# A change to a kernel

A Trainium2 kernel in Tile. Each change is traced through the code before it is run; then its result is given, and at the end why.

## The inputs

From the reference program:

~~~python
D_MODEL = 1024
BATCH = 1
SEQ = 2048
DEPTH = 1
GRID_W = 64
N_HEADS = 8
N_KV_HEADS = 2
HEAD_DIM = 64
GQA_GROUP = N_HEADS // N_KV_HEADS
ATTN_WIDTH = N_HEADS * HEAD_DIM
KV_WIDTH = N_KV_HEADS * HEAD_DIM
LRU_WIDTH = D_MODEL - ATTN_WIDTH
LRU_BLOCKS = 8
LRU_BLOCK = LRU_WIDTH // LRU_BLOCKS
LRU_C = 8.0
LRU_CONV_W = 4
D_FF = 3 * D_MODEL
FFN_CONV_W = 3
Q_BLOCK = 128
ROPE_THETA = 10000.0
EPS = 1e-6
IN_WIDTH = ATTN_WIDTH + 2 * KV_WIDTH + 2 * LRU_WIDTH
kernel_name = "hymba_attn_rglru_convffn_encoder"
_drawn_inputs = setup_inputs
def setup_inputs(seed: int = 0) -> dict:
    key = jax.random.key(seed)
    ks = jax.random.split(key, 32)
    f32 = jnp.float32
    def nrm(k, shape, scale):
        return jax.random.normal(k, shape, f32) * scale
    def gain(k, shape):
        return 1.0 + 0.02 * jax.random.normal(k, shape, f32)
    def lam_init(k):
        u = jax.random.uniform(k, (DEPTH, LRU_WIDTH), f32, 0.9, 0.999)
        a = u ** (1.0 / LRU_C)
        return jnp.log(a) - jnp.log1p(-a)
    L = DEPTH
    return {
        "x": jax.random.normal(ks[0], (BATCH, SEQ, D_MODEL), f32),
        "norm1_g": gain(ks[1], (L, D_MODEL)),
        "w_in": nrm(ks[2], (L, D_MODEL, IN_WIDTH), D_MODEL ** -0.5),
        "q_norm_g": gain(ks[3], (L, HEAD_DIM)),
        "k_norm_g": gain(ks[4], (L, HEAD_DIM)),
        "lru_conv_w": nrm(ks[5], (L, LRU_CONV_W, LRU_WIDTH), LRU_CONV_W ** -0.5),
        "lru_conv_b": nrm(ks[6], (L, LRU_WIDTH), 0.01),
        "wa_f": nrm(ks[7], (L, LRU_BLOCKS, LRU_BLOCK, LRU_BLOCK), LRU_BLOCK ** -0.5),
        "ba_f": nrm(ks[8], (L, LRU_BLOCKS, LRU_BLOCK), 0.01),
        "wx_f": nrm(ks[9], (L, LRU_BLOCKS, LRU_BLOCK, LRU_BLOCK), LRU_BLOCK ** -0.5),
        "bx_f": nrm(ks[10], (L, LRU_BLOCKS, LRU_BLOCK), 0.01),
        "lam_f": lam_init(ks[11]),
        "wa_b": nrm(ks[12], (L, LRU_BLOCKS, LRU_BLOCK, LRU_BLOCK), LRU_BLOCK ** -0.5),
        "ba_b": nrm(ks[13], (L, LRU_BLOCKS, LRU_BLOCK), 0.01),
        "wx_b": nrm(ks[14], (L, LRU_BLOCKS, LRU_BLOCK, LRU_BLOCK), LRU_BLOCK ** -0.5),
        "bx_b": nrm(ks[15], (L, LRU_BLOCKS, LRU_BLOCK), 0.01),
        "lam_b": lam_init(ks[16]),
        "w_out": nrm(ks[17], (L, D_MODEL, D_MODEL), D_MODEL ** -0.5),
        "norm2_g": gain(ks[18], (L, D_MODEL)),
        "w_up": nrm(ks[19], (L, D_MODEL, 2 * D_FF), D_MODEL ** -0.5),
        "up_conv_w": nrm(ks[20], (L, FFN_CONV_W, 2 * D_FF), FFN_CONV_W ** -0.5),
        "up_conv_b": nrm(ks[21], (L, 2 * D_FF), 0.01),
        "w_down": nrm(ks[22], (L, D_FF, D_MODEL), D_FF ** -0.5),
        "final_g": gain(ks[23], (D_MODEL,)),
    }
def setup_inputs(seed=0):
    import zlib
    import numpy as np
    out = dict(_drawn_inputs(seed))
    spreads = {}
    factors = {'norm1_g': 4.126,
     'q_norm_g': 8.0,
     'k_norm_g': 8.0,
     'ba_f': 43.027,
     'bx_f': 40.27,
     'ba_b': 47.772,
     'bx_b': 43.629,
     'norm2_g': 11.763,
     'up_conv_b': 22.38,
     'final_g': 8.447}
    for name, (base, spread) in spreads.items():
        noise = np.random.default_rng([zlib.crc32(name.encode()), seed]).standard_normal(out[name].shape)
        drawn = base * np.exp(spread * noise) if base else spread * noise
        out[name] = __import__('jax').numpy.asarray(drawn.astype(out[name].dtype))
    for name, factor in factors.items():
        out[name] = (out[name] * factor).astype(out[name].dtype)
    return out
~~~

## The kernel

This version passes the check below. Parts that the changes do not touch are left out, as marked.

~~~python
import math
from contextlib import ExitStack
import numpy as np
import concourse.bass as bass
import concourse.tile as tile
from concourse import mybir
from concourse._compat import with_exitstack
F32 = mybir.dt.float32
F32R = mybir.dt.float32r
BF16 = mybir.dt.bfloat16
I32 = mybir.dt.int32
AF = mybir.ActivationFunctionType
ALU = mybir.AluOpType
AX = mybir.AxisListType
PSUM = bass.MemoryType.PSUM
DRAM = bass.MemoryType.DRAM
S = 2048
D = 1024
KT = 8
NB = 4
# ... lines 21 to 23 left out
CT = 4
FT = 24
EPS = 1e-6
NU = NB * H
# ... lines 28 to 31 left out
def advance(g, n):
    for _ in range(n):
        next(g, None)
def tail_part(g, n):
    for _ in range(n):
        next(g, None)
        yield
def chain(*gens):
    for g in gens:
        yield from g
def run_all(*streams):
    live = [[g, 0, n] for g, n in streams if g is not None]
    while live:
        live.sort(key=lambda s: (s[1] + 1) / s[2])
        s = live[0]
        try:
            next(s[0])
# ... lines 49 to 51 left out
def weave(main, n, *sides):
    done = [0] * len(sides)
    for i in range(n):
        next(main, None)
        for j, (g, c, a, z) in enumerate(sides):
# ... lines 57 to 59 left out
    for _ in main:
        pass
@with_exitstack
def block_kernel(ctx, tc, x, g1, wqkv, wxy, qkg, rope, cw, cb, wg, bg, lam, w_out, g2,
                 w_up, ucw, ucb, w_down, gf, ident, out):
    nc = tc.nc
    ACT, DVE, POOL, PE, SP = nc.scalar, nc.vector, nc.gpsimd, nc.tensor, nc.sync
    def dma(out, in_, eng=SP):
        eng.dma_start(out=raw_bits(out), in_=raw_bits(in_))
    const = ctx.enter_context(tc.tile_pool(name="const", bufs=1))
    dram = ctx.enter_context(tc.tile_pool(name="dram", bufs=1, space=DRAM))
    q_d = [dram.tile([2, H * HD, 512], F32R, name=f"q_d{c}") for c in range(NB)]
    k_d = [dram.tile([2, 128, 512], F32R, name=f"k_d{c}") for c in range(NB)]
    v_d = [dram.tile([128, 4, KV, 128], F32R, name=f"v_d{c}") for c in range(NB)]
    lru_d = [dram.tile([128, 4, S], F32, name=f"lru_d{ct}") for ct in range(CT)]
    o_d = [dram.tile([4, 128, 512], F32, name=f"o_d{c}") for c in range(NB)]
    sig_d = dram.tile([NB * 4, 2, 512], F32, name="sig_d")
    rin_d = dram.tile([NB * 4, 2, 512], F32, name="rin_d")
    last_d = dram.tile([2, 192, 512], F32, name="last_d")
    mx_d = [dram.tile([1, 512], F32R, name=f"mx_d{i}") for i in range(2)]
# ... lines 80 to 85 stand in the diff
        y = pool.tile([128, n], F32, tag=f"{tag}y", name=f"{tag}y")
        t = pool.tile([128, n], F32, tag=f"{tag}t", name=f"{tag}t")
        DVE.tensor_scalar(v, ss, scale, EPS, ALU.mult, ALU.add)
        DVE.tensor_scalar(t.bitcast(I32), v.bitcast(I32), 1, None, ALU.arith_shift_right)
        DVE.tensor_scalar(y.bitcast(I32), t.bitcast(I32), -1, 0x5F3759DF, ALU.mult, ALU.add)
        for _ in range(3):
            newton(v, y, t)
        return y
    def inv_sqrt(pool, ss, n, scale, tag):
        v = pool.tile([128, n], F32, tag=f"{tag}v", name=f"{tag}v")
        y = pool.tile([128, n], F32, tag=f"{tag}y", name=f"{tag}y")
        t = pool.tile([128, n], F32, tag=f"{tag}t", name=f"{tag}t")
        ACT.activation(out=y, in_=ss, func=AF.Sqrt, scale=scale, bias=eps_s)
        DVE.tensor_scalar(v, ss, scale, EPS, ALU.mult, ALU.add)
        DVE.reciprocal(out=y, in_=y)
        newton(v, y, t)
        return y
    def newton(v, y, t):
        DVE.tensor_tensor(out=t, in0=y, in1=y, op=ALU.mult)
        DVE.scalar_tensor_tensor(out=t, in0=t, scalar=-0.5, in1=v, op0=ALU.mult, op1=ALU.mult)
        DVE.scalar_tensor_tensor(out=y, in0=t, scalar=1.5, in1=y, op0=ALU.add, op1=ALU.mult)
    def split(hi, lo, src, e_hi, e_lo):
        if e_hi is ACT:
            ACT.activation(out=hi, in_=src, func=AF.Copy)
        elif e_hi is POOL:
            POOL.tensor_scalar(hi, src, 1.0, 1.0, ALU.mult, ALU.mult)
        else:
            DVE.tensor_copy(hi, src)
        e_lo.tensor_tensor(out=lo, in0=src, in1=f32(hi), op=ALU.subtract)
    def transposed_split(ps_pool, src, g, dst, on_dve):
        for k in range(KT):
            tp = ps_pool.tile([128, 512], F32, tag="tp", name="tp")
            for r in range(4):
                PE.transpose(tp[:, r * 128:(r + 1) * 128], src[r][:, k * 128:(k + 1) * 128], idn)
            hi, lo, done = dst(k)
            if k not in on_dve:
                ACT.activation(out=hi, in_=tp, func=AF.Copy, scale=g[:, k:k + 1])
            else:
                DVE.tensor_scalar(hi, tp, g[:, k:k + 1], None, ALU.mult)
            DVE.scalar_tensor_tensor(out=lo, in0=tp, scalar=g[:, k:k + 1], in1=f32(hi), op0=ALU.mult, op1=ALU.subtract)
# ... lines 126 to 128 left out
    with tc.manual_schedule():
        idn = const.tile([128, 128], F32, name="idn")
        g1_s = const.tile([128, KT], F32, name="g1_s")
        g2_s = const.tile([128, KT], F32, name="g2_s")
        eps_s = const.tile([128, 1], F32, name="eps_s")
        rstd1 = const.tile([128, 16], F32, name="rstd1")
        def opener(stack, side="left"):
            def pool(name, bufs, **kw):
                return stack.enter_context(tc.tile_pool(name=name, bufs=bufs, side=side, **kw))
            return pool
        ph1 = ExitStack()
        pool = opener(ph1)
        hp = pool("hp", 9)
        xp = pool("xp", 4)
        ps_t = pool("ps_t", 2, space=PSUM)
        ps_m = pool("ps_m", 4, space=PSUM)
        phr = ExitStack()
        pool = opener(phr, "right")
        ps_g = pool("ps_g", 2, space=PSUM)
# ... lines 148 to 151 left out
        rawp = pool("b_raw", 2)
        phy = ExitStack()
        wyp = opener(phy, "right")("b_wy", 1)
        xt, hT = {}, {}
        def load_x(b):
            xt[b] = []
            for r in range(4):
                t = xp.tile([128, D], F32, tag="x", name="x_t")
                dma(out=t, in_=x[(b * 4 + r) * 128:(b * 4 + r + 1) * 128, :])
                xt[b].append(t)
        def inv_rms0():
            for r in range(4):
                y = rstd1[:, r:r + 1]
                ss = t2p.tile([128, 2], F32, tag="ss", name="ss")
                junk = t2p.tile([128, D], BF16, tag="gy", name="junk")
                ACT.activation(out=junk, in_=xt[0][r], func=AF.Square, accum_out=ss[:, 0:1])
                ACT.activation(out=y, in_=ss[:, 0:1], func=AF.Sqrt, scale=1.0 / D, bias=eps_s)
                DVE.reciprocal(out=y, in_=y)
                DVE.tensor_scalar(xt[0][r], xt[0][r], y, 1.0, ALU.mult, ALU.mult)
        def prep(b, first, eng):
            for r0 in (0, 2):
                if first:
                    ss = t2p.tile([128, 2], F32, tag="ss", name="ss")
                    for r in (r0, r0 + 1):
                        junk = t2p.tile([128, D], BF16, tag="gy", name="junk")
                        ACT.activation(out=junk, in_=xt[b][r], func=AF.Square, accum_out=ss[:, r - r0:r - r0 + 1])
                        yield
                    y = rsqrt(t2p, ss, 2, 1.0 / D, "r2")
                    DVE.tensor_copy(rstd1[:, b * 4 + r0:b * 4 + r0 + 2], y)
                for r in (r0, r0 + 1):
                    y = rstd1[:, b * 4 + r:b * 4 + r + 1]
                    if eng is ACT:
                        ACT.activation(out=xt[b][r], in_=xt[b][r], func=AF.Copy, scale=y)
                    else:
                        eng.tensor_scalar(xt[b][r], xt[b][r], y, 1.0, ALU.mult, ALU.mult)
                    yield
        def trans(b, after, on_dve=()):
# ... lines 189 to 261 left out
        def lru_conv(s, e, b, ct):
# ... lines 263 to 265 left out
            src = lambda j: xr[b, ct][:, o + j - 2:o + j - 2 + n]
# ... lines 267 to 344 left out
        def lru_of(b):
            todo = [(s, e, {}) for s, e in pieces[b]]
            while todo:
                s, e, xcs = todo.pop(0)
                ahead = None
                if todo:
                    s2, e2, xcs2 = todo[0]
# ... lines 352 to 360 left out
        def load_w(ct):
            wp = wxp if ct < CT else wyp
            if ct in (2, 3):
                raw = [gyp.tile([128, 512], F32, tag="gy", name="raw").rearrange("p (a b) -> p a b", b=128)
                       for _ in range(2)]
                for j in range(2):
                    dma(out=raw[j], in_=wxy[ct][:, j * 4:j * 4 + 4, :])
            else:
                t = rawp.tile([128, KT, 128], F32, tag="raw", name="raw")
                dma(out=t, in_=wxy[ct])
                raw = [t[:, 0:4], t[:, 4:8]]
            hi = wp.tile([128, KT, 128], F32R, name=f"wx_hi{ct}")
            lo = wp.tile([128, KT, 128], F32R, name=f"wx_lo{ct}")
            wx[ct] = hi, lo
            return raw
        def split_w(ct, raw, e_hi=POOL, e_lo=POOL):
# ... lines 377 to 380 left out
        def project(b, ct0):
            ps = {}
            def mm(i, k):
                if i not in ps:
                    ps[i] = ps_m.tile([128, 512], F32, tag="pm", name="pm")
                w_hi, w_lo = wx[ct0 + i]
# ... lines 387 to 441 left out
        raw = [load_w(0)]
        dma(out=idn, in_=ident)
        dma(out=g1_s, in_=g1)
        raw += [load_w(ct) for ct in (1, 2, 3)]
        for t, src in ((cw_s, cw), (cb_s, cb), (lam_s, lam), (bg_s, bg), (g2_s, g2)):
# ... lines 447 to 463 left out
        raws = []
        more = iter([(slice(k, k + 2), slice(0, 512)) for k in range(0, KT, 2)]
                    + [(slice(k, k + 4), slice(512, 768)) for k in range(0, KT, 4)])
        def load_raw():
            cut = next(more, None)
            if cut:
                w = cut[1].stop - cut[1].start
                raws.append(rawp.tile([128, 1024 // w, w], F32, tag="raw", name="raw"))
                dma(out=raws[-1], in_=wqkv[:, cut[0], cut[1]])
        for b in range(NB - 1):
# ... lines 474 to 476 left out
            side = lru_of(b)
# ... lines 478 to 493 left out
        with ExitStack() as ph:
            pool = opener(ph)
            wp = pool("a_w", 1)
# ... lines 497 to 631 left out
            def load_kv(b):
                cols = slice(b * 512, (b + 1) * 512)
# ... lines 634 to 645 left out
            rpool = opener(phk, "right")
# ... lines 647 to 748 left out
        def split_wo():
            for k in range(KT):
                raw = lp.tile([128, D], F32, tag="l", name="raw")
# ... lines 752 to 755 left out
                for j in range(4):
                    cols = slice(j * 256, j * 256 + 256)
# ... lines 758 to 764 left out
        def mix_parts(v):
            cols = slice(v * 256, (v + 1) * 256)
            def load(ct):
                t = lp.tile([128, 4, 256], F32, tag="l", name="l")
                dma(out=t, in_=lru_d[ct][:, :, cols])
                return t
# ... lines 771 to 873 left out
                    e = pool.tile([128, 512], F32, tag=f"a{half}", name="fa")
# ... lines 875 to 966 left out
        phb, pht, phs, phf = ExitStack(), ExitStack(), ExitStack(), ExitStack()
        pool = opener(phb)
        ops_.append(pool("d_o", 1))
        mlps[0] = pool("d_ml0", 1)
        mps[0] = pool("d_m0", 1)
        ps_m = pool("d_pm", 4, space=PSUM)
        rpool = opener(phf, "right")
        fkp = [rpool("e_f0", 1)]
        tbp = [rpool("e_b", 1)]
        tap = rpool("e_s", 1)
        rawp = rpool("e_raw", 3)
        phx = ExitStack()
        axp = opener(phx, "right")("e_ax", 1)
        rpool = opener(pht, "right")
        xp = rpool("d_x", 5)
        hs = rpool("d_hs", 4)
        sp_ = rpool("d_s", 2)
        ps_t = [opener(phs, "right")("d_pt", 4, space=PSUM)]
        NV = 2 * NB
        xt, x1t, sums = {}, {}, {}
        def load_x(n):
            if n >= 0:
                xt[n] = xp.tile([128, D], F32, tag="x", name="x_t")
                dma(out=xt[n], in_=x[n * 128:(n + 1) * 128, :])
        def emit_out(v):
            ss = sp_.tile([128, 2], F32, tag="ss", name="ss")
            x1t[v] = []
            for r in range(2):
                n0 = 2 * v + 1 - r
                rows = slice((1 - r) * 128, (2 - r) * 128)
                ps = [ps_m.tile([128, 512], F32, tag="po", name="po") for _ in range(2)]
                x1 = xt.pop(n0)
                for i in range(2):
                    n = 0
                    for k in (4, 5, 6, 7, 0, 1, 2, 3):
                        hi, lo = mix[v, k]
                        for lh, rh in ((hi, wo_hi), (hi, wo_lo), (lo, wo_hi)):
                            PE.matmul(ps[i], lhsT=lh[:, rows], rhs=rh[:, k, i * 512:(i + 1) * 512],
# ... lines 1005 to 1008 left out
                    cols = slice(i * 512, i * 512 + 512)
                    DVE.tensor_tensor(out=x1[:, cols], in0=ps[i], in1=x1[:, cols], op=ALU.add)
                junk = sp_.tile([128, D], BF16, tag="junk", name="junk")
                ACT.activation(out=junk, in_=x1, func=AF.Square, accum_out=ss[:, r:r + 1])
                dma(out=x1_d[n0 // 4][n0 % 4], in_=x1, eng=ACT)
                x1t[v].append(x1)
# ... lines 1015 to 1018 left out
        def scale_rows(v):
            y = inv_sqrt(sp_, sums.pop(v), 2, 1.0 / D, "r2")
            for r in range(2):
                ACT.activation(out=x1t[v][r], in_=x1t[v][r], func=AF.Copy, scale=y[:, r:r + 1])
        def finish_last():
            w = 3
            a, y, b, rr = (hs.tile([128, 512], F32, tag="st", name="fl") for _ in range(4))
            sc = sp_.tile([128, 8], F32, tag="sc", name="sc")
            dma(out=sc, in_=sig_d[w].rearrange("h (p q) -> (h p) q", q=8))
            for half in range(2):
                rows = slice(half * 64, half * 64 + 64)
                for i, t in enumerate((a, y, b)):
                    dma(out=t[rows], in_=last_d[half, i * 64:i * 64 + 64])
            yield
            DVE.reciprocal(out=sc, in_=sc)
            POOL.tensor_tensor(out=a, in0=a, in1=y, op=ALU.add)
            POOL.tensor_tensor(out=a, in0=a, in1=b, op=ALU.add)
# ... lines 1036 to 1038 left out
            for half in range(2):
                dma(out=rr[half * 64:half * 64 + 64], in_=rin_d[w, half:half + 1, :].to_broadcast([64, 512]))
            yield
            POOL.tensor_tensor(out=a, in0=a, in1=rr, op=ALU.mult)
            yield
            dma(out=o_d[0][3], in_=a)
        def emit_h2(v):
            src = x1t.pop(v)
            for k0 in range(0, KT, 2):
                tp = ps_t[-1].tile([128, 2, 256], F32, tag="tp", name="tp")
                for j in range(2):
                    for r in range(2):
                        PE.transpose(tp[:, j, (1 - r) * 128:(2 - r) * 128],
                                     src[r][:, (k0 + j) * 128:(k0 + j + 1) * 128], idn)
                t = hs.tile([128, 2, 256], F32, tag="st", name="st")
                ACT.activation(out=t[:, 0], in_=tp[:, 0], func=AF.Copy, scale=g2_s[:, k0:k0 + 1])
                DVE.tensor_scalar(t[:, 1], tp[:, 1], g2_s[:, k0 + 1:k0 + 2], None, ALU.mult)
# ... lines 1056 to 1061 stand in the diff
        def load_w(i):
# ... lines 1063 to 1068 stand in the diff
                raws[i].append(flat(raw))
                yield
        def load_b(h, k, n=0):
            got[h, k] = []
            for kk in (k, k + 4):
                for c in (2 * h, 2 * h + 1):
                    t = tbp[n].tile([128, 512], F32, tag=f"b{len(got[h, k])}", name="b")
                    dma(out=t, in_=h2_d[c][:, kk, :])
                    got[h, k].append(t)
                    yield
        ORDER = (0, 5, 2, 4, 3, 1, 6)
        t3s = {}
        def b_sums(h, k, eng):
            b11, b12, b21, b22 = got[h, k]
            t3 = t3s[h, k] = tbp[0].tile([128, 512], F32, tag="t3", name="t3")
            eng.tensor_tensor(out=t3, in0=b22, in1=b12, op=ALU.subtract)
            yield
            eng.tensor_tensor(out=b12, in0=b12, in1=b11, op=ALU.subtract)
            yield
        def form(j, k, src):
            t = fkp[k].tile([128, 2, 512], F32R, tag=f"f{j}{k}", name="fb")
            split(t[:, 0], t[:, 1], src, ACT, DVE)
            fb[j, k] = t
        def b_forms(h, k):
            if (h, k) not in t3s:
                for _ in b_sums(h, k, DVE):
                    pass
            b11, b12, b21, b22 = got.pop((h, k))
            t3 = t3s.pop((h, k))
            form(0, k, b11)
            yield
            form(5, k, b22)
            yield
            form(2, k, t3)
            DVE.tensor_tensor(out=b11, in0=t3, in1=b11, op=ALU.add)
            yield
            form(4, k, b21)
            yield
            form(3, k, b12)
            DVE.tensor_tensor(out=b21, in0=b21, in1=b11, op=ALU.subtract)
            yield
            form(1, k, b11)
            yield
            form(6, k, b21)
            yield
# ... lines 1114 to 1119 stand in the diff
            eng.tensor_tensor(out=s2, in0=s1, in1=a11, op=ALU.subtract)
            yield s2
            eng.tensor_tensor(out=a21, in0=a11, in1=a21, op=ALU.subtract)
            yield a21
            yield s1
            yield a12
            eng.tensor_tensor(out=s4, in0=a12, in1=s2, op=ALU.subtract)
            yield s4
            yield a22
        first = []
        def a_first():
            for j, src in enumerate(a_srcs(0)):
                t = axp.tile([128, 2, 128], F32R, tag=f"x{j}", name="ax")
                split(t[:, 0], t[:, 1], src[:, 0:128], ACT, DVE)
                first.append((src, t))
                yield
        for n in (15, 14):
            load_x(n)
        nxt = mix_parts(NV - 2)
        next(nxt)
        more = iter(())
        for v in range(NV - 1, -1, -1):
            out_ = emit_out(v)
            if v == NV - 2:
                last = finish_last()
            advance(nxt, 1)
            advance(out_, 1)
            if v == 2:
                more = chain(more, b_forms(1, 0))
            if v == 1:
                more = chain(load_b(1, 1), a_first(), b_sums(1, 1, POOL))
            advance(more, 2)
            advance(nxt, 1)
            run_all((tail_part(nxt, 4), 4), (tail_part(out_, 6), 6))
            if v < NV - 1:
                next(last, None)
            h2_ = emit_h2(v + 1) if v + 1 < NV else iter(())
            advance(nxt, 1)
            advance(out_, 2)
            advance(nxt, 1)
# ... lines 1160 to 1163 left out
            if v < NV - 1:
                next(last, None)
# ... lines 1166 to 1168 left out
            if v == 5:
                more = load_w(0)
            if v == 3:
                more = load_b(1, 0)
            advance(more, {5: 1, 4: 1, 3: 2}.get(v, 5))
            advance(out_, 3)
            nxt = mix_parts(v - 2) if v > 1 else None
            if nxt:
                next(nxt)
            else:
                nxt = iter(())
            for _ in out_:
                pass
            load_x(2 * v - 2)
        phs.close()
        phb.close()
        phw.close()
        phu = ExitStack()
        pool = opener(phu)
        phk2 = ExitStack()
        ps_k = opener(phk2)("e_pk", 1, space=PSUM)
        ps_t.append(opener(pht, "right")("e_pt", 1, space=PSUM))
        banks = {}
        def bank(j):
            banks[j] = ps_k.tile([128, 512], F32, tag=f"b{j}", name="pu")
            return banks[j]
        def mms(i, j, k, ps, start, stop, more=False):
            whi, wlo = fa[i][j](k)
            hi, lo = fb[j, k][:, 0], fb[j, k][:, 1]
            for n, (lh, rh) in enumerate(((whi, hi), (whi, lo), (wlo, hi))):
                PE.matmul(ps, lhsT=lh, rhs=rh, start=start and n == 0, stop=stop and n == 2, skip_group_check=more)
        def cut(t):
            return lambda k: (t[:, 0, k * 128:k * 128 + 128], t[:, 1, k * 128:k * 128 + 128])
        def by_tile(i, k):
            for j in ORDER:
                if k == 0:
                    bank(j)
                mms(i, j, k, banks[j], k == 0, k == 3)
                yield j
        def run(g):
            for _ in g:
                pass
        fa[0] = [cut(t) for _, t in first]
# ... lines 1212 to 1216 left out
        for n, j in enumerate(ORDER):
            if n == 3:
                scale_rows(0)
            src = first[j][0]
# ... lines 1221 to 1223 left out
        fa[0] = [cut(more[j]) for j in range(7)]
# ... lines 1225 to 1240 left out
        rpool = opener(phy := ExitStack(), "right")
        yp = rpool("e_y", 1)
        cp = rpool("e_c", 1)
        yg, yv = (yp.tile([128, D + 4], F32, name=f"y{t}") for t in range(2))
        ug, uv = (yp.tile([128, D + 1], F32, name=f"u{t}") for t in range(2))
        u2 = yp.tile([128, 512], F32, name="u2")
# ... lines 1247 to 1249 left out
        dma(out=ucw_s, in_=ucw)
        dma(out=ucb_s, in_=ucb)
# ... lines 1252 to 1254 left out
        def a_forms(i, srcs_=None):
            if i >= len(steps):
                return
            if i == FT:
                fa[i] = fa[i - 1]
                return
            fa[i] = []
            srcs = srcs_ or a_srcs(i)
            now = next(srcs)
            while now is not None:
                then = next(srcs, None)
                t = ap.tile([128, 2, 512], F32R, tag="a", name="fa")
                split(t[:, 0], t[:, 1], now, ACT, DVE)
                fa[i].append(cut(t))
                now = then
                yield
        def add(out, a, ps):
            DVE.tensor_tensor(out=out, in0=ps, in1=a, op=ALU.add)
        def copy(out, ps):
            ACT.activation(out=out, in_=ps, func=AF.Copy)
        g1c, g2c, v1c, v2c = (t[:, o:o + 512] for t in (yg, yv) for o in (1, 513))
        def out_by_tile():
            b = dict(banks)
            copy(u2, b[0])
            copy(g1c, b[0])
# ... lines 1280 to 1285 left out
            add(u2, u2, b[1])
            add(v2c, u2, b[2])
            add(v1c, u2, b[2])
            add(v2c, v2c, b[3])
            add(g2c, u2, b[3])
# ... lines 1291 to 1294 left out
        def conv(i):
            h, f = steps[i]
            w = D if h else D + 1
            def taps(t, y, u, o):
                DVE.scalar_tensor_tensor(out=u[:, 0:w], in0=y[:, o:o + w], scalar=ucw_s[:, t * FT + f, o:o + 1],
                                         in1=u[:, 0:w], op0=ALU.mult, op1=ALU.add)
            def middle(t, y, u):
                ch = t * FT + f
                if h:
                    ACT.activation(out=sv[:, f, t, :], in_=y[:, 1:3], func=AF.Copy)
                else:
                    ACT.activation(out=y[:, D + 1:D + 3], in_=sv[:, f, t, :], func=AF.Copy)
                ACT.activation(out=u[:, 0:w], in_=y[:, 1:1 + w], func=AF.Identity, scale=ucw_s[:, ch, 1:2],
                               bias=ucb_s[:, ch:ch + 1])
# ... lines 1309 to 1322 left out
            dma(out=g_d[f][:, 1025 * h:1025 * h + (w - h)], in_=ug[:, h:w], eng=ACT)
            yield
        def step(i, before, side, nxt):
            run(load_w(i + 2))
            b = {}
            for slot, j in enumerate((0, 1, 2, 3, 4, 5, 6)):
                own = {4: 0, 5: 3, 6: 2}.get(j, j)
                ps = b[j] = bank(own) if own == j else b[own]
                for k in range(4):
                    mms(i, j, k, ps, own == j and k == 0, own == j and k == 3, own != j)
                if slot == 1:
                    copy(u2, b[0])
                if slot == 2:
                    add(u2, u2, b[1])
                next(before, None)
                if slot == 3:
                    add(v2c, u2, b[2])
                if slot == 4:
                    add(v2c, v2c, b[3])
                if slot == 5:
                    copy(g1c, b[0])
                if slot == 6:
                    add(g2c, u2, b[3])
                next(nxt, None)
                next(side, None)
            run(before)
            def rest():
                add(v1c, u2, b[2])
                yield from conv(i)
            return rest()
# ... lines 1353 to 1388 stand in the diff
                if k == 3:
                    run(before)
                    out = None
                for j in by_tile(i, k):
                    if k == 3:
                        out = out or out_by_tile()
                        next(out)
                    else:
# ... lines 1397 to 1563 stand in the diff
    t = np.arange(S)
    ang = np.concatenate([(t // 64).astype(np.float32)[:, None] * inv, (t % 64).astype(np.float32)[:, None] * inv], 1)
    cos, sin = np.cos(ang), np.sin(ang)
    tab = np.stack([np.concatenate([cos, cos], 1), np.concatenate([-sin, sin], 1)])
    return np.ascontiguousarray(tab.reshape(2, 16, 128, HD).transpose(2, 0, 1, 3)).astype(np.float32)
def kernel(**inputs):
    import concourse.bacc as bacc
    from concourse.bass_utils import run_bass_kernel_spmd
    a = {k: np.asarray(v) for k, v in inputs.items()}
    perm = np.concatenate([np.arange(0, 16), np.arange(32, 48), np.arange(16, 32), np.arange(48, 64)])
    w = a["w_in"][0]
    AW, KW, LW = 512, 128, 512
    heads = lambda m: m.reshape(D, -1, HD)[:, :, perm].reshape(D, -1)
    ktile = lambda m: m.reshape(KT, 128, -1).transpose(1, 0, 2)
    col = lambda v, n: v.reshape(n, 128).T
    wqkv = ktile(np.concatenate([heads(w[:, :AW]), heads(w[:, AW:AW + KW]), w[:, AW + KW:AW + 2 * KW]], 1))
    wxy = w[:, AW + 2 * KW:].reshape(KT, 128, 2 * CT, 128).transpose(2, 1, 0, 3)
    wg = np.zeros((128, 4, CT, 128), np.float32)
    bg = np.zeros((128, 4, CT), np.float32)
    for g, (m, bias) in enumerate((("wa_f", "ba_f"), ("wx_f", "bx_f"), ("wa_b", "ba_b"), ("wx_b", "bx_b"))):
        for ct in range(CT):
            for hh in range(2):
                rows = slice(hh * 64, hh * 64 + 64)
                wg[rows, g, ct, rows] = a[m][0, 2 * ct + hh]
        bg[:, g, :] = a[bias][0].reshape(CT, 128).T
    arrays = {
        "x": a["x"][0],
        "g1": col(a["norm1_g"][0], KT),
# ... lines 1592 to 1601 left out
        "g2": col(a["norm2_g"][0], KT),
        "w_up": a["w_up"][0].reshape(KT, 128, 2 * FT, 128).transpose(2, 1, 0, 3),
        "ucw": a["up_conv_w"][0].reshape(3, 2 * FT, 128).transpose(2, 1, 0),
        "ucb": col(a["up_conv_b"][0], 2 * FT),
        "w_down": a["w_down"][0].reshape(FT, 128, D),
        "gf": a["final_g"].reshape(1, D),
# ... lines 1608 to 1611 left out
    for name, v in arrays.items():
        v = np.ascontiguousarray(v)
        feed[f"in_{name}"] = v
        args.append(nc.dram_tensor(f"in_{name}", v.shape, mybir.dt.from_np(v.dtype), kind="ExternalInput").ap())
    args.append(nc.dram_tensor("out_0", (S, D), F32, kind="ExternalOutput").ap())
# ... lines 1617 to 1619 left out
    return r.results[0]["out_0"].reshape(1, S, D)
~~~

## The check

Each version is built for the chip and then run in the instruction-level simulator with its race detector on. The run must end, and the outputs must be finite and agree with the reference within bounds. A version can fail by a data race, a semaphore race, a deadlock, NaN or inf, wrong values, a read of memory that it has not written, or a refusal by the build. The simulator fills memory that was never written with NaN and refuses most reads of bytes that still belong to an earlier tile. Tile gives a tile its slot at its first write; tiles of one tag take their slots in the order in which the code first writes them, while other ready work may be reordered; a deadlock over slots is found when the kernel is built. The race detector takes semaphore waits and drains, with what follows from them, as order. Queue order serves between TensorE's matmuls and transposes, except in the row-tile case below; on another engine it does not order a compute instruction's write after an earlier compute instruction's read, whatever the distance. It also counts as data races, when nothing orders them, two engines on one PSUM bank and 32-partition quadrant, reads included; two matmuls from different row tiles of one tiling mode into one bank and quadrant; and two Pool instructions in which different Q7 cores both read or both write the same 16 partitions, the cores being counted from each operand's start partition. A wait on an engine's compute instruction covers its earlier compute instructions. Most reads of SBUF or PSUM bytes last written under another tensor's name are refused, padding included.

## Change 1, to the kernel above

~~~diff
--- before.py
+++ after.py
@@ -80,6 +80,7 @@
     x1_d = [dram.tile([4, 128, D], F32, name=f"x1_d{c}") for c in range(NB)]
     h2_d = [dram.tile([128, KT, 512], F32, name=f"h2_d{c}") for c in range(NB)]
     t_d = [dram.tile([128, 4, 512], F32, name=f"t_d{k}") for k in range(4)]
+    wt_d = [dram.tile([128, 4, 512], F32, name=f"wt_d{n}") for n in range(FT // 2)]
     g_d = [dram.tile([128, S], F32, name=f"g_d{f}") for f in range(FT)]
     def rsqrt(pool, ss, n, scale, tag):
         v = pool.tile([128, n], F32, tag=f"{tag}v", name=f"{tag}v")
@@ -1056,6 +1057,8 @@
                 dma(out=h2_d[v // 2][:, k0:k0 + 2, v % 2 * 256:v % 2 * 256 + 256], in_=t)
                 yield
         steps = [(1, f) for f in range(FT)] + [(0, f) for f in range(FT - 1, -1, -1)]
+        steps += [(q, rp) for q in (2, 1, 0) for rp in range(NV)]
+        UP = 2 * FT
         raws, fa, fb, got = {}, {}, {}, {}
         def flat(t):
             return t.rearrange("p a b -> p (a b)")
@@ -1063,6 +1066,16 @@
             if i >= len(steps) or i == FT:
                 return
             raws[i] = []
+            if i >= UP:
+                q, rp = steps[i]
+                for e in range(2):
+                    raw = rawp.tile([128, KT, 128], F32, tag="raw", name="raw")
+                    raws[i].append(flat(raw))
+                    for k in range(4):
+                        dma(out=raw.rearrange("p (r k) c -> p r k c", r=2)[:, :, k, :],
+                            in_=g_d[8 * q + 4 * e + k][:, rp * 256:rp * 256 + 256].rearrange("p (r c) -> p r c", r=2))
+                    yield
+                return
             for t in (steps[i][1], FT + steps[i][1]):
                 raw = rawp.tile([128, KT, 128], F32, tag="raw", name="raw")
                 dma(out=raw, in_=w_up[t])
@@ -1114,6 +1127,8 @@
         def a_srcs(i, eng=POOL):
             g, v = raws.pop(i)
             a11, a12, a21, a22 = g[:, 0:512], g[:, 512:1024], v[:, 0:512], v[:, 512:1024]
+            if i >= UP:
+                a12, a21 = a21, a12
             s1, s2, s4 = (tap.tile([128, 512], F32, tag=f"s{n}", name="s") for n in (1, 2, 4))
             eng.tensor_tensor(out=s1, in0=a21, in1=a22, op=ALU.add)
             yield a11
@@ -1353,36 +1368,45 @@
         def wait(n):
             for _ in range(n):
                 yield
-        def sums_ahead():
-            for k in range(4):
-                yield from load_b(0, k)
-                for _ in range(10):
-                    yield
-                yield from b_sums(0, k, DVE)
-                b11, b12, b21, b22 = got.pop((0, k))
-                t3 = t3s.pop((0, k))
-                yield
-                DVE.tensor_tensor(out=b11, in0=t3, in1=b11, op=ALU.add)
-                yield
-                DVE.tensor_tensor(out=b21, in0=b21, in1=b11, op=ALU.subtract)
-                for _ in range(3):
-                    yield
-                for n, t in enumerate((t3, b12, b11, b21)):
-                    dma(out=t_d[k][:, n, :], in_=t)
-                for _ in range(6):
-                    yield
-        ring, todo = [], []
-        def load_ring():
+        def sums_ahead(srcs, d, n):
+            b = []
+            for m, src in enumerate(srcs):
+                t = tbp[0].tile([128, 512], F32, tag=f"b{m}", name="b")
+                dma(out=t, in_=src)
+                b.append(t)
+            yield
+            for _ in range(n):
+                yield
+            b11, b12, b21, b22 = b
+            t3 = tbp[0].tile([128, 512], F32, tag="t3", name="t3")
+            DVE.tensor_tensor(out=t3, in0=b22, in1=b12, op=ALU.subtract)
+            yield
+            DVE.tensor_tensor(out=b12, in0=b12, in1=b11, op=ALU.subtract)
+            yield
+            DVE.tensor_tensor(out=b11, in0=t3, in1=b11, op=ALU.add)
+            yield
+            DVE.tensor_tensor(out=b21, in0=b21, in1=b11, op=ALU.subtract)
+            yield
+            yield
+            for m, t in enumerate((t3, b12, b11, b21)):
+                dma(out=d[:, m, :], in_=t)
+            yield
+            yield
+        def rows_srcs(k):
+            return [h2_d[c][:, kk, :] for kk in (k, k + 4) for c in (0, 1)]
+        def down_srcs(n):
+            f = n // 4 * 8 + n % 4
+            return [w_down[ff][:, c:c + 512] for ff in (f, f + 4) for c in (0, 512)]
+        ring = []
+        def load_ring(srcs, d):
             n = len(ring)
             if n >= 28:
                 return
             j, k = n // 4, n % 4
             t = tbp[n % 9 // 5].tile([128, 512], F32, tag=("t3", "b0", "b1", "b2", "b3", "b0", "b1", "b2", "b3")[n % 9],
                                      name="rg")
-            src = {0: h2_d[0][:, k, :], 4: h2_d[0][:, k + 4, :], 5: h2_d[1][:, k + 4, :]}
-            for m, jj in enumerate((2, 3, 1, 6)):
-                src[jj] = t_d[k][:, m, :]
-            dma(out=t, in_=src[j])
+            m = {2: 0, 3: 1, 1: 2, 6: 3}.get(j)
+            dma(out=t, in_=srcs(k)[{0: 0, 4: 2, 5: 3}[j]] if m is None else d(k)[:, m, :])
             ring.append(t)
         def step_by_tile(i, before, made):
             for k in range(made, 4):
@@ -1397,167 +1421,137 @@
                         next(before, None)
             run(out)
             return conv(i)
-        def remake():
+        def remake(what):
             for n in range(28):
                 form(n // 4, n % 4, ring[n])
-                load_ring()
+                load_ring(*what)
                 if n % 4 == 3:
                     yield
+            ring.clear()
         run(b_forms(1, 3))
         nxt = a_forms(1, a_srcs(1, DVE))
         advance(nxt, 2)
         left = chain(wait(2), step_by_tile(0, iter(()), 3))
         run(nxt)
         run(load_w(2))
-        side = sums_ahead()
+        rows_ = (rows_srcs, lambda k: t_d[k])
+        downs = [(lambda k, q=q: down_srcs(4 * q + k), lambda k, q=q: wt_d[4 * q + k]) for q in range(3)]
+        sums_w = [sums_ahead(down_srcs(n), wt_d[n], 6) for n in (8, 9, 10, 11, 4, 5, 6, 7, 0, 1, 2, 3)]
+        side = chain(*[sums_ahead(rows_srcs(k), t_d[k], 6) for k in range(4)], *sums_w[:5])
+        changes = {FT - 1: rows_, UP - 1: downs[2], UP + NV - 1: downs[1], UP + 2 * NV - 1: downs[0]}
+        acc, dpool = {}, []
+        gf_s = []
+        def row_tile(i, r):
+            n = 2 * steps[i][1] + r
+            return x1_d[n // 4][n % 4], n * 128
+        def load_acc(i):
+            if i < UP or i >= len(steps):
+                return
+            acc[i] = []
+            for r in range(2):
+                for c in range(2):
+                    m = 2 * r + c
+                    if dpool:
+                        t = dpool[0].tile([128, 512], F32, tag=f"x{m}", name="x1_t")
+                    else:
+                        t = tbp[i - UP].tile([128, 512], F32, tag=f"b{m}", name="x1_t")
+                    dma(out=t, in_=row_tile(i, r)[0][:, c * 512:c * 512 + 512])
+                    acc[i].append(t)
+        def down(i, before, side, nxt):
+            run(load_w(i + 2))
+            b = {}
+            x11, x12, x21, x22 = acc.pop(i)
+            u = (dpool[0] if dpool else tbp[0]).tile([128, 512], F32, tag="u" if dpool else "t3", name="u2")
+            for j in range(7):
+                own = {4: 0, 5: 3, 6: 2}.get(j, j)
+                ps = b[j] = bank(own) if own == j else b[own]
+                for k in range(4):
+                    mms(i, j, k, ps, own == j and k == 0, own == j and k == 3, own != j)
+                if j == 1:
+                    copy(u, b[0])
+                if j == 2:
+                    add(u, u, b[1])
+                next(before, None)
+                if j == 3:
+                    add(x22, x22, b[2])
+                    DVE.tensor_tensor(out=x21, in0=x21, in1=u, op=ALU.add)
+                if j == 4:
+                    add(x22, x22, b[3])
+                    DVE.tensor_tensor(out=x12, in0=x12, in1=u, op=ALU.add)
+                if j == 5:
+                    add(x11, x11, b[0])
+                    DVE.tensor_tensor(out=x22, in0=x22, in1=u, op=ALU.add)
+                    load_acc(i + 1)
+                if j == 6:
+                    add(x12, x12, b[3])
+                next(nxt, None)
+                next(side, None)
+            run(before)
+            def rest():
+                add(x21, x21, b[2])
+                x = ((x11, x12), (x21, x22))
+                if steps[i][0]:
+                    yield
+                    yield
+                    for r in range(2):
+                        for c in range(2):
+                            dma(out=row_tile(i, r)[0][:, c * 512:c * 512 + 512], in_=x[r][c], eng=ACT)
+                    yield
+                    return
+                ys = []
+                for r in range(2):
+                    s2 = dpool[1].tile([128, 2], F32, tag="s2", name="s2")
+                    for c in range(2):
+                        junk = tbp[1].tile([128, D], BF16, tag="b0", name="junk")
+                        ACT.activation(out=junk[:, 0:512], in_=x[r][c], func=AF.Square, accum_out=s2[:, c:c + 1])
+                    y = dpool[1].tile([128, 1], F32, tag="r1", name="r1")
+                    DVE.tensor_tensor(out=s2[:, 0:1], in0=s2[:, 0:1], in1=s2[:, 1:2], op=ALU.add)
+                    ACT.activation(out=y, in_=s2[:, 0:1], func=AF.Sqrt, scale=1.0 / D, bias=eps_s)
+                    ys.append(y)
+                yield
+                for r in range(2):
+                    DVE.reciprocal(out=ys[r], in_=ys[r])
+                    for c in range(2):
+                        DVE.scalar_tensor_tensor(out=x[r][c], in0=x[r][c], scalar=ys[r], in1=gf_s[c],
+                                                 op0=ALU.mult, op1=ALU.mult)
+                    yield
+                    n0 = row_tile(i, r)[1]
+                    for c in range(2):
+                        dma(out=out[n0:n0 + 128, c * 512:c * 512 + 512], in_=x[r][c], eng=ACT)
+                yield
+            return rest()
         for i in range(1, len(steps)):
-            if i == FT - 2:
+            if i + 1 in changes:
                 run(side)
                 for _ in range(9):
-                    load_ring()
+                    load_ring(*changes[i + 1])
+            what = remake(changes[i]) if i in changes else side
+            nxt = a_forms(i + 1)
+            if i < UP:
+                left = step(i, left, what if i > 1 else iter(()), nxt)
+            else:
+                if i == UP + 2 * NV:
+                    for c in range(2):
+                        t = tbp[1].tile([128, 512], F32, tag=f"b{2 + c}", name="gf_s")
+                        dma(out=t, in_=gf[:, c * 512:c * 512 + 512].to_broadcast([128, 512]))
+                        gf_s.append(t)
+                left = down(i, left, what, nxt)
+            run(nxt)
+            if i in changes:
+                run(what)
             if i == FT - 1:
-                left = step(i, left, remake(), iter(()))
-                fa[i + 1] = fa[i]
-            elif i < len(steps) - 1:
-                left = step(i, left, side if i > 1 else iter(()), a_forms(i + 1))
-        with ExitStack() as ph:
-            pool = opener(ph)
-            units = [(c, f) for c in range(NB - 1, -1, -1) for f in range(FT)]
-            gw, x1s, po, rw = {}, {}, {}, {}
-            HELD = 3
-            def load(n):
-                if n >= len(units) or n in rw:
-                    return
-                c, f = units[n]
-                if n == 0:
-                    wraw = flat(rawp.tile([128, KT, 128], F32, tag="raw", name="wraw"))
-                    graw = tbp[0].tile([128, 512], F32, tag="t3", name="graw")
-                else:
-                    wraw = wrp.tile([128, D], F32, tag="w", name="wraw")
-                    graw = grp.tile([128, 512], F32, tag="g", name="graw")
-                dma(out=wraw, in_=w_down[f])
-                dma(out=graw, in_=g_d[f][:, c * 512:(c + 1) * 512])
-                rw[n] = wraw, graw
-            def prep0():
-                load(0)
-                yield
-                yield
-                yield
-                wraw, graw = rw[0]
-                g = [tbp[0].tile([128, 512], F32R, tag=f"b{n}", name="dg") for n in (2, 3)]
-                split(g[0], g[1], graw, ACT, DVE)
-                yield
-                w_hi = flat(rawp.tile([128, KT, 128], F32R, tag="raw", name="dw"))
-                w_lo = [tbp[0].tile([128, 512], F32R, tag=f"b{n}", name="dw") for n in (0, 1)]
-                for j in range(2):
-                    cols = slice(j * 512, (j + 1) * 512)
-                    split(w_hi[:, cols], w_lo[j], wraw[:, cols], ACT, DVE)
-                    yield
-                gw[0] = lambda a, rows: g[a][:, rows], lambda b, j: w_lo[j] if b else w_hi[:, j * 512:(j + 1) * 512]
-            def prep(n):
-                if n >= len(units):
-                    return
-                load(n)
-                load(n + 1)
-                load(n + 2)
-                wraw, graw = rw[n]
-                g = gp.tile([128, 2, 512], F32R, tag="g", name="dg")
-                w = wp.tile([128, 2, D], F32R, tag="w", name="dw")
-                split(g[:, 0], g[:, 1], graw, ACT, POOL)
-                split(w[:, 0], w[:, 1], wraw, ACT, DVE)
-                gw[n] = lambda a, rows: g[:, a, rows], lambda b, j: w[:, b, j * 512:(j + 1) * 512]
-            def load_x1(c):
-                for r in range(4):
-                    t = x1s[c, r] = xp.tile([128, D], F32, tag="x", name="x1_t")
-                    dma(out=t, in_=x1_d[c][r])
-            def down(n, r):
-                c, f = units[n]
-                if f == 0:
-                    po[r] = [ps_d.tile([128, 512], F32, tag=f"o{r}{j}", name="po") for j in range(2)]
-                g, w = gw[n]
-                rows = slice(r * 128, (r + 1) * 128)
-                for j in range(2):
-                    for m, (a, b) in enumerate(((0, 0), (0, 1), (1, 0))):
-                        PE.matmul(po[r][j], lhsT=g(a, rows), rhs=w(b, j), start=f == 0 and m == 0,
-                                  stop=f == FT - 1 and m == 2)
-            def finish_rows(c, r):
-                d = x1s.pop((c, r))
-                end = (c, r) == (0, 3)
-                s2 = se.tile([128, 2], F32, tag="s2", name="s2")
-                junk = se.tile([128, D], BF16, tag="junk", name="junk")
-                for j in range(2):
-                    cols = slice(j * 512, (j + 1) * 512)
-                    DVE.tensor_tensor(out=d[:, cols], in0=po[r][j], in1=d[:, cols], op=ALU.add)
-                    if end:
-                        ACT.activation(out=junk[:, cols], in_=d[:, cols], func=AF.Square, accum_out=s2[:, j:j + 1])
-                if end:
-                    DVE.tensor_tensor(out=s2[:, 0:1], in0=s2[:, 0:1], in1=s2[:, 1:2], op=ALU.add)
-                else:
-                    ACT.activation(out=junk, in_=d, func=AF.Square, accum_out=s2[:, 0:1])
-                y = se.tile([128, 1], F32, tag="r1", name="r1")
-                ACT.activation(out=y, in_=s2[:, 0:1], func=AF.Sqrt, scale=1.0 / D, bias=eps_s)
-                yield
-                DVE.reciprocal(out=y, in_=y)
-                n = 2 if end else 1
-                for j in range(n):
-                    cols = slice(j * D // n, (j + 1) * D // n)
-                    DVE.scalar_tensor_tensor(out=d[:, cols], in0=d[:, cols], scalar=y, in1=gf_s[:, cols],
-                                             op0=ALU.mult, op1=ALU.mult)
-                    dma(out=out[c * 512 + r * 128:c * 512 + (r + 1) * 128, cols], in_=d[:, cols])
-            left = step(len(steps) - 1, left, iter(()), prep0())
-            phu.close()
-            phk2.close()
-            gp = pool("f_g", 6)
-            wp = pool("f_w", 6)
-            grp = pool("f_gr", 3)
-            wrp = pool("f_wr", 3)
-            ps_d = pool("f_pd", 1, space=PSUM)
-            next(left)
-            for n in range(1, HELD):
-                prep(n)
-            run(left)
-            for r in range(4):
-                down(0, r)
-            phy.close()
-            phf.close()
-            xp = pool("f_x", 6)
-            se = pool("f_s", 2)
-            cp = pool("f_c", 1)
-            gf_s = cp.tile([128, D], F32, name="gf_s")
-            dma(out=gf_s, in_=gf.to_broadcast([128, D]))
-            last = iter(())
-            for n0 in range(0, len(units), FT):
-                c = units[n0][0]
-                if n0 == 0:
-                    for n in range(1, HELD):
-                        prep(HELD + n - 1)
-                        for r in range(4):
-                            down(n, r)
-                    prep(2 * HELD - 1)
-                else:
-                    for r in range(4):
-                        for n in range(n0, n0 + HELD):
-                            down(n, r)
-                        if r < HELD:
-                            prep(n0 + HELD + r)
-                for n in range(n0 + HELD, n0 + FT - HELD):
-                    prep(n + HELD)
-                    for r in range(4):
-                        down(n, r)
-                    if n == n0 + 8:
-                        load_x1(c)
-                for r in range(4):
-                    for n in range(n0 + FT - HELD, n0 + FT):
-                        down(n, r)
-                    if r < HELD:
-                        prep(n0 + FT + r)
-                    now = finish_rows(c, r)
-                    next(now)
-                    for _ in last:
-                        pass
-                    last = now
-            for _ in last:
-                pass
+                side = chain(*sums_w[5:])
+            if i == UP - 1:
+                load_acc(UP)
+            if i == UP:
+                phy.close()
+                rpool = opener(phy, "right")
+                dpool += [rpool("f_x", 2), rpool("f_s", 2)]
+        run(left)
+        phy.close()
+        phu.close()
+        phk2.close()
+        phf.close()
 def _tables():
     half = HD // 2
     inv = (1.0 / (np.float32(10000.0) ** (np.arange(0, half, 2, dtype=np.float32) / np.float32(half)))).astype(np.float32)
~~~

### Trace

1. Hunks in order.
- `wt_d`: 12 DRAM tiles [128, 4, 512].
- `steps` grows by 24 entries (q in 2, 1, 0; rp 0..7). `UP` = 48 and the length is 72.
- `load_w`: for i >= 48, two `raw` tiles, each filled by four DMAs from `g_d`.
- `a_srcs`: swaps a12 and a21 for i >= 48.
- `sums_ahead` and `load_ring` take their sources as arguments; `remake(what)` clears `ring`.
- `load_acc` and `down`: tags b0..b3 and t3 of `tbp`, then x0..x3 and u of `f_x`, s2 and r1 of `f_s`; PSUM banks 0..3.
- The driver loop and the pool closings are rewritten. The old down phase (`ps_d` and its pools) goes.

2. Operand layout. With q=2, rp=0, e=0, DMA k fills `raw` flat columns r*512 + k*128 + c from `g_d[16+k]`, token r*128 + c. Both sides of each DMA are [128, 2, 128], and four of them cover all 1024 columns. Columns 0:512 of `g` are then rows 0 with the first K half (A11). Columns 512:1024 are rows 1 with the first K half (A21). `v` holds A12 and A22. Unswapped names would be wrong; `a12, a21 = a21, a12` puts them right. `cut` takes k*128, matching f = 16+k. `down_srcs(8)` gives f = 8//4*8+0 = 16 and, in order, (16, c0), (16, c512), (20, c0), (20, c512), which are b11, b12, b21, b22. K agrees on both sides.

3. The seven products. `a_srcs` yields a11, s2, s3, s1, a12, s4, a22. Bank 0 takes P0 and P4, bank 1 P1, bank 2 P2 and P6, bank 3 P3 and P5. In `down`, u = P0 by `copy` at j=1, before P4 is traced, and then u += P1.
- x22: b2 (P2) at j=3, b3 (P3) at j=4 before j=5 adds P5, and u at j=5. Correct.
- x21: u at j=3, then b2 (P2+P6) in `rest`. Correct.
- x12: u at j=4, b3 (P3+P5) at j=6. Correct.
- x11: b0 (P0+P4) at j=5. Correct.
Each add has one PSUM input, and in1 lies in SBUF. These are DVE and ACT instructions, so nothing on Pool touches PSUM.

4. Does the late read of bank 2 survive? `rest` runs its first `add(x21, x21, b[2])` at the next step's j=0, and `bank(2)` is taken again at j=2. The read is traced before the new write. The same holds from step 47 into `down(48)`.

5. Accumulation flags. The first matmul of an own bank has start; P4 to P6 run with start=False and `skip_group_check`. Bank 0's bits were set by P0 over all 128 partitions and 512 columns. The Trainium skill's PSUM page says that a matmul without `first_mm` then adds, and that engine reads leave the bits alone. Each product is a whole bank, so no other group's clear can hit it.

6. Schedule of B. `changes` = {23, 47, 55, 63}. At i=22 the sums are drained and nine ring tiles are loaded; at 23 `remake` turns them into row forms. The map {2:0, 3:1, 1:2, 6:3} meets the stores (t3, b12, b11, b21), and {0:0, 4:2, 5:3} picks b11, b21, b22. `remake` forms j after the slot-j matmuls have been traced, 4 forms to each of 7 yields. `run(what)` then reaches `ring.clear()`, so at 46 the ring starts from zero. Step 47 makes q=2, 55 makes q=1 and 63 makes q=0, which agrees with the order of `steps`.

7. Are all `wt_d` tiles written? Each `sums_ahead` has 14 yields. Nine of them make 126, against 7*20 = 140 slots over i=2..21. The other seven make 98 from i=24. `run(side)` drains whatever remains, and n=8..11 come first anyway.

8. When are the `g_d` reads legal? `load_w(48)` runs at step 46 and reads f 16..23; their h=0 parts come from steps 24..31. `g_d[0]` is finished by the conv that `down(48)` runs, and its first read is `load_w(64)` at step 62. Columns 0..1024 (h=0) and 1025..2047 (h=1) leave no hole.

9. Slots of the row tiles. `load_acc(48)` runs after `run(what)` at 47, taking tbp[0] b0..b3, whose ring readers are all traced. `load_acc(49)` sits inside `down(48)` with `dpool` still empty, so it takes tbp[1]. From 50 on, `dpool` tags with two buffers serve. At step 50, j=5, `load_acc(51)` needs a second slot that is unused. At step 51, `load_acc(52)` waits for acc[50], whose ACT stores were traced at j=2. In the last round `rest` ends by its fourth advance, also before j=5. The ring at 54 and 62 finds `tbp` free.

10. Can the SP queue wedge? `rawp` has three slots. At step 47, raws[48] holds two, raws[49]'s first tile takes the third, and its second waits for raws[48]'s `g`. That tile's last reader is the a21 split at slot 2, traced before slot 2's `next(side)`. Ring tile 9 was traced in slot 0, so it sits behind this wait on SP; its reader, form 9, comes in slot 2 after the a21 split. Forms 0..8 use preloaded tiles. The chain therefore advances. Steps 55 and 63 repeat it, and `load_acc` at slot 5 waits only on stores already issued.

11. Closing `phy` after `down(48)`: `run(before)` has finished the last conv, so yg, yv, ug, uv, u2 and the conv constants have no later reader. The new pools need 5*2*2048 bytes plus small tiles, about 20.6 KB. The printed `e_y` tiles take 18,472 bytes and `e_c` holds around 1.1 KB more. Growth is near 1 KB; the bufs of `ap` and the remaining pools are left out, so the total cannot be formed.

12. Write-back and finish. `row_tile` gives n = 2rp + r, matching the g columns rp*256 + r*128. The x1_d write for rp=7 in round q=2 is traced during step 56, and its read is `load_acc(63)` at step 62, a tracked DRAM dependence. For q=0 nothing is written back. Both halves' squares go to s2 columns 0 and 1, are summed, rooted and inverted. `gf_s` is loaded at 64 into tbp[1] b2 and b3, after `remake` at 63; junk uses b0, and 1024 bf16 fill the same 2 KiB. y has two buffers and two users per step.

13. End and names. `a_forms(72)` and `load_w(72)` return. `a_forms(24)` aliases fa[23] without asking for raws[24]. `out` in `rest` is the kernel argument, and the local `x` shadows only within `rest`. `run(left)` completes step 71 before the pools close.

14. Weighing. No arithmetic, slot or ordering fault was found. The riskiest new access is the fourth-slot raw load beside the ring at step 47, closed by the a21 split standing before `next(side)`. What stays open is about 1 KB of SBUF growth, a possible refusal by the build. The forecast is a pass.

Verdict before the run: it passes the check (chance of passing: 80 in 100).

### Result

The version passed the check. It also gave the right result on a Trainium2 chip.

## Why change 1 passed

A near version deadlocked:

~~~text
DeadlockException: Deadlock detected!
Tile raw_14134 (needed by I-14135, InstDMACopy from kernel.py::68) is waiting for a slot of tag 'raw' (without tag= or offset=, a tile's tag is its name) of pool 'e_raw' (bufs=3); all of that tag's slots are held by raw_13985, raw_13987, raw_14132.
If the tiles on a line above must be live at the same time, raise bufs= for their tag or give some of them another tag.
  line 1609, in kernel: with tile.TileContext(nc) as tc:
~~~

From that version to this one:

~~~diff
--- before.py
+++ after.py
@@ -1437,6 +1437,6 @@
         rows_ = (rows_srcs, lambda k: t_d[k])
         downs = [(lambda k, q=q: down_srcs(4 * q + k), lambda k, q=q: wt_d[4 * q + k]) for q in range(3)]
-        sums_w = [sums_ahead(down_srcs(n), wt_d[n], 2) for n in (8, 9, 10, 11, 4, 5, 6, 7, 0, 1, 2, 3)]
-        side = chain(*[sums_ahead(rows_srcs(k), t_d[k], 6) for k in range(4)], *sums_w[:4])
+        sums_w = [sums_ahead(down_srcs(n), wt_d[n], 6) for n in (8, 9, 10, 11, 4, 5, 6, 7, 0, 1, 2, 3)]
+        side = chain(*[sums_ahead(rows_srcs(k), t_d[k], 6) for k in range(4)], *sums_w[:5])
         changes = {FT - 1: rows_, UP - 1: downs[2], UP + NV - 1: downs[1], UP + 2 * NV - 1: downs[0]}
         acc, dpool = {}, []
@@ -1538,6 +1538,8 @@
                 left = down(i, left, what, nxt)
             run(nxt)
+            if i in changes:
+                run(what)
             if i == FT - 1:
-                side = chain(*sums_w[4:])
+                side = chain(*sums_w[5:])
             if i == UP - 1:
                 load_acc(UP)
~~~

The easiest place to break is the SP queue in an up step. `run(load_w(i + 2))` puts the second raw load behind a full `e_raw` (three slots). For `i < UP`, the oldest tile `g` stays live through slot 4, where the Pool `s4` and the `a12` split read it. A sum that DVE meets before them must not need a load queued on SP after that raw load.

With wait 6, `sums_ahead` has 14 yields, two steps of seven. Its loads go out in slot 0, and the first DVE sum comes in slot 0 of the next step.

The near version waited 2 in the `w_down` sums only, giving them 10 yields. The four row parts still waited 6 and fill steps 2 to 9. At step 10 the loads come in slot 0 and the DVE sum in slot 3. That sum waits for loads behind the blocked raw load, which waits for the slot-4 split behind the sum on DVE. The message fits: three raw tiles held, a fourth wanted. It names no step, so step 10 is likely.

The near version also lacked `run(what)`. `remake` yields at n = 27 and seven `next` calls never reach `ring.clear()`, so 28 old tiles would remain and `load_ring` would return. Not run: the build stopped. The added `run(what)` closes this.

The trace in hindsight. Step 6 closed one real risk by following `run(what)` to `ring.clear()`, and step 10 asked the right question about SP. Step 10 followed the cycle only for steps 47, 55 and 63, though, where ring loads run and `a21` is the last use of `g`. The ordinary up steps, with `sums_ahead` beside `load_w` and `g` held to slot 4, were not traced. Step 7 counted the 14 yields only for completeness, so the alignment that keeps the queues moving went unseen. Step 14 therefore named a lesser risk as the worst. Step 11 left the SBUF total open on left-out lines; the passing build settles it, and the chip run confirms the result.

To carry over. Under `tc.manual_schedule()`, when a generator woven into a step issues loads on a queue behind a slot-blocked load, count its yields: the first consumer of those loads must be traced after the blocked slot's readers that also need the engine on which it stands. Check also that code after a generator's last yield is reached.
